# A change to a kernel

A Trainium2 kernel in raw Bass. Each change is traced through the code before it is run; then its result is given, and at the end why.

## The inputs

From the reference program:

~~~python
D_MODEL = 2048
BATCH = 1
SEQ = 256
DEPTH = 1
CHUNK = 64
PLE_DIM = 256
DN_HEADS = 16
DN_HEAD_DIM = 128
DN_WIDTH = DN_HEADS * DN_HEAD_DIM
SHORT_CONV = 4
CONV_CH = D_MODEL
CONV_KERNEL = 31
N_BRANCHES = 2
EPS = 1e-6
IN_SIZES = (3 * DN_WIDTH,
            DN_WIDTH,
            DN_HEADS,
            DN_HEADS,
            2 * CONV_CH,
            CONV_CH,
            N_BRANCHES * D_MODEL)
IN_COLS = sum(IN_SIZES)
N_HEADS = 16
QK_NOPE_DIM = 128
ROPE_DIM = 64
V_HEAD_DIM = 128
Q_LORA_RANK = 512
KV_LORA_RANK = 512
MLA_WIDTH = N_HEADS * V_HEAD_DIM
CONV_WIDTH = D_MODEL
CONV_K = 3
ROPE_THETA = 10000.0
RMS_EPS = 1e-6
BLOCK_Q = 128
IN_SPLIT = [
    Q_LORA_RANK,
    KV_LORA_RANK,
    ROPE_DIM,
    MLA_WIDTH,
    CONV_WIDTH,
    CONV_WIDTH,
    CONV_WIDTH,
    CONV_WIDTH,
    D_MODEL,
    D_MODEL,
]
IN_TOTAL = sum(IN_SPLIT)
_drawn_inputs = setup_inputs
def setup_inputs(seed=0):
    out = dict(first_inputs(seed))
    for name, value in second_inputs(seed + 1).items():
        if name != "x":
            out[name + "_2"] = value
    return out
def setup_inputs(seed=0):
    import zlib
    import numpy as np
    out = dict(_drawn_inputs(seed))
    spreads = {}
    factors = {'b_gate': 8.0,
     'b_dw': 2.892,
     'ln_b': 6.536,
     'pre_norm_g_2': 2.822,
     'q_a_norm_g_2': 8.0,
     'kv_a_norm_g_2': 8.0,
     'post_norm_g_2': 5.432}
    for name, (base, spread) in spreads.items():
        noise = np.random.default_rng([zlib.crc32(name.encode()), seed]).standard_normal(out[name].shape)
        drawn = base * np.exp(spread * noise) if base else spread * noise
        out[name] = __import__('jax').numpy.asarray(drawn.astype(out[name].dtype))
    for name, factor in factors.items():
        out[name] = (out[name] * factor).astype(out[name].dtype)
    return out
~~~

## The kernel

This version passes the check below. Parts that the changes do not touch are left out, as marked.

~~~python
from contextlib import ExitStack
import concourse.bass as bass
from concourse import mybir
ALU = mybir.AluOpType
ACT = mybir.ActivationFunctionType
AX = mybir.AxisListType
F32 = mybir.dt.float32
F32R = mybir.dt.float32r
I32 = mybir.dt.int32
P = 128
TOK = 256
TT = TOK // P
D = 2048
KT = D // P
NB = 512
NJ = D // NB
CT = NB // P
# ... lines 18 to 22 left out
LEAD = 3
LO_CREDIT = 2 * RAW
EPS = 1e-6
ROW_BYTES = 512
OWN_BYTES = 49 * 1024
HEADS, DK = 16, 128
# ... lines 29 to 73 left out
R_DW, R_BDW, R_LNG, R_LNB, R_GPRE, R_GPRE2, R_CW2, R_SC = 0, 31, 32, 33, 34, 35, 36, 40
N_ROWS = R_SC + 3 * SHORT
SQ_X, SQ_LN, SQ_MIX, SQ_PLE, SQ_PLE1, SQ_X2, SQ_OUT, SQ_OUT1 = range(1, 9)
RSTD_X, RSTD_LN, RSTD_MIX, RSTD_PLE, RSTD_PLE1, RSTD_X2, RSTD_QA, RSTD_KV, RSTD_OUT, RSTD_OUT1 = range(1, 11)
OP_HT, OP_X1, OP_H2, OP_LAT = 0, NJ, 2 * NJ, 3 * NJ
OP_M, OP_ATTN, OP_Y = 0, NJ, 2 * NJ
ROWS_X = TT
ROWS_PLE = ROWS_X + TT * NJ
# ... lines 82 to 90 stand in the diff
TR_GAINS, TR_NARROW, TR_ROWS = range(1, 4)
SMALL_DECAYS, SMALL_SUM, SMALL_MEAN, SMALL_RSTD, SMALL_P = range(1, 6)
ROW_SLOT = P // KT
# ... lines 94 to 110 left out
        self.kn, self.hn, self.bn = len(halves), sum(n for n, _ in halves), blocks
# ... lines 112 to 150 left out
def op_bank(base, j):
    return 2 * ((j + (base == OP_X1)) % 2)
class Chain:
    def __init__(self, eng, sem):
        self.eng, self.sem, self.n = eng, sem, 0
# ... lines 156 to 158 left out
    def wait(self, lag=0):
        if self.n > lag:
            self.eng.wait_ge(self.sem, self.n - lag)
    def link(self, ins):
        self.inc(ins)
        self.wait()
# ... lines 165 to 173 left out
def build_layer(nc, t, out):
    PH, HALVES = plan()
    ctx = ExitStack()
    sems = {}
    def sem(name):
        if name not in sems:
            sems[name] = ctx.enter_context(nc.semaphore(name))
        return sems[name]
    def sb(name, shape, dt=F32, stack=ctx):
        return stack.enter_context(nc.sbuf_tensor(name, shape, dt))
# ... lines 184 to 203 left out
    with ctx:
        ident = sb("ident", [P, P])
# ... lines 206 to 213 left out
        pc = sb("pc", [P, KT, N_ROWS])
        pc2 = sb("pc2", [P, N_ROWS2])
        lnh = sb("lnh", [P, KT, 2])
        neg_half = sb("neg_half", [P, 1])
# ... lines 218 to 225 left out
        stat = sb("stat", [P, 64])
# ... lines 227 to 299 left out
        with ExitStack() as st:
            s1 = lambda n, shape, dt=F32: sb(n, shape, dt, st)
            mix = s1("mix", [P, TT, D])
# ... lines 303 to 307 left out
            r2h, r2l = s1("r2h", [P, KT, TOK], F32R), s1("r2l", [P, KT, TOK], F32R)
# ... lines 309 to 336 left out
        with ExitStack() as st:
# ... lines 338 to 340 left out
            thz = s1("thz", [P, TT, NB])
            assert nc.sbuf_base <= own_end
        outst, x2r, gpost2 = thm, thc, gpost
# ... lines 344 to 348 left out
        acc = ctx.enter_context(nc.psum_tensor("acc", [P, 2, TT, NB], F32))
        X = ctx.enter_context(nc.psum_tensor("aux", [P, 4, NB], F32))
        landed = [sem(f"raw_landed{i}") for i in range(RAW)]
        hi_ready, lo_ready, w_used = sem("hi_ready"), sem("lo_ready"), sem("w_used")
        acc_free = [sem("acc0_free"), sem("acc1_free")]
        def used(ph, hl, i=0):
            return HL + ph.h0 + hl + 1 + i * ph.hn
        def freed(ph, bl, i=0):
            return 2 * ((ph.b0 + bl) // 2) + 2 + i * ph.bn
        block = ctx.enter_context(nc.Block())
        @block.sync
        def _(sp):
# ... lines 361 to 378 left out
            def place(r, n):
                slot, at = divmod(r * KT, P)
# ... lines 381 to 439 left out
            for x in range(TT):
                for j in range(NJ):
                    js = slice(j * NB, (j + 1) * NB)
                    sp.wait_ge(sem("out_ready"), NJ * x + j + 1)
                    sp.dma_start(tok(out[0])[:, x, js], outst[:, x, js]).then_inc(sem("out_done"), 16)
            sp.wait_ge(sem("out_done"), 16 * TT * NJ)
        @block.gpsimd
        def _(pool):
            c = Chain(pool, sem("pool_order"))
            g = nc.gpsimd
            c.link(g.memset(ident[:], 0.0))
            c.link(g.affine_select(out=ident[:], in_=ident[:], compare_op=ALU.not_equal, fill=1.0, base=0,
                                   pattern=[[-1, P]], channel_multiplier=1))
            pool.sem_inc(sem("mask_ready"), 1)
            c.link(g.memset(neg_half[:], -0.5))
            def rsqrt(dst, src, scale, ready, value, post=None, half=None, square=None):
                pool.wait_ge(ready, value)
                n = src.shape[-1]
                c.link(g.tensor_scalar(dst, src, scale, EPS, ALU.mult, ALU.add))
                c.link(g.tensor_tensor(dst, dst, neg_half[:, 0:1].to_broadcast([P, n]), ALU.pow))
                if post is not None:
                    c.link(g.tensor_scalar(dst, dst, post, None, ALU.mult))
                if half is not None:
# ... lines 463 to 468 stand in the diff
            pool.dma_start(inv_f[:], t["inv_freq"][0].partition_broadcast(P)).then_inc(sem("small_landed"), 16)
            with nc.allow_non_contiguous_dma(reason="256 positions"):
# ... lines 471 to 486 left out
            pool.sem_inc(sem("mask_ready"), 1)
# ... lines 488 to 506 left out
            pool.sem_inc(sem("mask_ready"), 1)
            def read_quarters(land, src, landed):
                for q in range(P // TURN):
                    pool.dma_start(land[q * TURN:(q + 1) * TURN].rearrange("p (m c) -> p m c", c=P),
                                   src[:, q * P:(q + 1) * P].rearrange("(m t) c -> t m c", t=TURN)).then_inc(landed, 16)
            def turn(src, land, n):
                pool.dma_start(tok(turn_dram), src).then_inc(sem("turn_out"), 16)
# ... lines 514 to 549 left out
            rsqrt(var[:], var[:], 1.0 / PARTS, sem("square_ready"), SQ_LN)
# ... lines 551 to 641 left out
            def load_gate(kind, j, n):
                src = gate_dram[kind, bass.ds(j, 1)].rearrange("a p n -> p (a n)")
                pool.dma_start(gth[n].rearrange("p t n -> p (t n)"), src).then_inc(sem(f"tile_landed{n}"), 16)
# ... lines 645 to 674 left out
            for j in range(NJ):
                if j >= 2:
                    pool.wait_ge(sem("op_ready"), j - 1)
# ... lines 678 to 685 stand in the diff
            c.link(g.memset(amask[:], 0.0))
            for at in (0, 2 * P):
                m = amask[:, at:at + P]
                c.link(g.affine_select(out=m, in_=m, compare_op=ALU.is_ge, fill=-1e30, base=0, pattern=[[-1, P]], channel_multiplier=1))
            pool.sem_inc(sem("mask_ready"), 1)
            rsqrt(stat[:, 48:50], stat[:, 44:46], 1.0 / LORA, acc_free[0], freed(PH["QA"], 0))
            rsqrt(stat[:, 50:52], stat[:, 46:48], 1.0 / LORA, acc_free[1], freed(PH["KVA"], 0))
            pool.sem_inc(sem("ost_free"), 1)
            pool.sem_inc(sem("ct_free"), 1)
# ... lines 695 to 703 left out
            for i in range(NJ):
# ... lines 705 to 709 left out
                pool.sem_inc(sem("ost_free"), 1)
                pool.wait_ge(acc_free[1], freed(PH["FC"], 5, i))
                turn(cg[:], turn_land, 2 * i + 1 + TURNS_FC)
                pool.wait_ge(acc_free[1], freed(PH["FC"], 7, i))
# ... lines 714 to 720 left out
                pool.sem_inc(sem("ct_free"), 1)
# ... lines 722 to 726 left out
            pool.dma_start(gpost2[:], t["post_norm_g_2"].partition_broadcast(P)).then_inc(sem("gains_landed"), 16)
            pool.wait_ge(sem("cT_out"), 32 * NJ)
            for q in range(NJ):
                reload(cT_dram, (r2h, r2l), PH["FZ"], 0, q)
            for j in range(NJ - 1):
                pool.wait_ge(sem("m_ready"), OP_Y + j + 1)
# ... lines 733 to 740 stand in the diff
            A = nc.scalar.activation
            def split(h, i=0, hn=0, kn=0):
# ... lines 743 to 746 left out
                act.wait_ge(w_used, h + 1 + i * hn)
                nc.scalar.copy(w_hi[:, h % HL, 0:n], raw[:, k % RAW, x * HALF:x * HALF + n]).then_inc(hi_ready, 1)
            def ahead(ph, hl, i=0):
                split(ph.h0 + hl + LEAD, i, ph.hn, ph.kn)
            def sig(ins, name, value):
                ins.then_inc(sem(name), 1)
                act.wait_ge(sem(name), value)
# ... lines 754 to 756 left out
            def x_scaled(q):
                A(xt[:, 0, q * NB:(q + 1) * NB], xt[:, 0, q * NB:(q + 1) * NB], ACT.Copy, scale=stat[:, 2:3]).then_inc(sem("xn0_ready"), 1)
            def stationary_hi(dst, kt, bank, scale_col, tr_sem, tr_value, hi_sem, hi_value):
                act.wait_ge(tr_sem, tr_value)
                c.inc(A(dst[:, kt], X[:, bank, 0:TOK], ACT.Copy, scale=scale_col[0]))
                sig(A(dst[:, kt + 1], X[:, bank, TOK:2 * TOK], ACT.Copy, scale=scale_col[1]), hi_sem, hi_value)
            def x_hi(m):
                stationary_hi(r1h, 2 * m, m % 4, [pc[:, 2 * m + q, R_GPRE:R_GPRE + 1] for q in range(2)],
                              sem("xT_tr"), m + 1, "op_hi", 2 * OP_HT + m + 1)
            act.wait_ge(sem("rstd_ready"), RSTD_X)
# ... lines 767 to 774 left out
            def decays_softplus():
# ... lines 776 to 780 left out
                act.sem_inc(sem("table_ready"), 1)
            def decays_exp():
# ... lines 783 to 786 left out
                act.sem_inc(sem("table_ready"), 1)
# ... lines 788 to 883 left out
            def own(ph, hl, i, first):
                for n, (evac, _, pad, (_, conv_end), silu, back) in enumerate(OWN_FIRST if first else OWN):
                    if hl == back + 1 and n < 2:
# ... lines 887 to 892 left out
                        squares = cy[:].rearrange("p h n -> p (h n)")
# ... lines 894 to 1064 left out
            def evac_square(dst, ssq, scratch, ph, bl, i, scale=lambda x: 1.0):
                s = (ph.b0 + bl) % 2
                act.wait_ge(w_used, used(ph, 8 * bl + 7, i))
                for x in range(TT):
                    c.link(A(dst(x), acc[:, s, x], ACT.Copy, scale=scale(x)))
                for x in range(TT):
                    A(scratch(x), dst(x), ACT.Square, accum_out=ssq(x)).then_inc(acc_free[s], 1)
                act.wait_ge(acc_free[s], freed(ph, bl, i))
# ... lines 1073 to 1086 left out
            def stationary_block(dst, j, base, scale=lambda kt: 1.0):
                act.wait_ge(sem("op_tr"), base - OP_X1 + j + 1)
                bank0 = op_bank(base, j)
                for q in range(2):
                    for a in range(2):
                        kt = CT * j + 2 * q + a
                        ins = A(dst[:, kt], X[:, bank0 + q, a * TOK:(a + 1) * TOK], ACT.Copy, scale=scale(kt))
                        if a == 0:
                            c.inc(ins)
                    sig(ins, "op_hi", 2 * (base + j) + q + 1)
            def projected(n):
                act.wait_ge(w_used, used(PH["PLEP"], 2 * n + 1))
# ... lines 1099 to 1101 left out
                for x in range(TT):
                    nc.scalar.copy(e[:, x, 2 * n * NB:(2 * n + 1) * NB], acc[:, n, x]).then_inc(acc_free[n], 1)
            ph = PH["PLEP"]
            for hl in range(ph.hn):
# ... lines 1106 to 1108 left out
                if hl == 3:
                    stationary_block(r1h, 0, OP_X1)
                    projected(1)
            ph = PH["PLEG"]
            def ple_gate(j):
                half_tanh(pth, j % 2, used(ph, 8 * j + 7), "tanh_ready")
            def ple_squares(j):
                act.wait_ge(sem("ple_gated"), j + 1)
                for x in range(TT):
                    sig(A(pth[:, x], e[:, x, j * NB:(j + 1) * NB], ACT.Square, accum_out=stat[:, 24 + NJ * x + j:25 + NJ * x + j]),
# ... lines 1119 to 1125 stand in the diff
                if at_block(hl, 0) is not None:
                    ple_gate(at_block(hl, 0))
# ... lines 1128 to 1172 stand in the diff
                        sig(A(pth[:, x], mix[:, x, j * NB:(j + 1) * NB], ACT.Square, accum_out=stat[:, 32 + NJ * x + j:33 + NJ * x + j]),
                            "row_sq", ROWS_PLE + 2 * j + x + 1)
            ahead(PH["KR"], 0)
            act.wait_ge(sem("once_landed"), LANDED_X2_OUT)
            act.wait_ge(sem("rstd_ready"), RSTD_X2)
            latent(PH["QA"], qa_t, 44)
            gain = lambda kt: pc2[:, kt:kt + 1]
            for hl in range(PH["KVA"].hn):
                ahead(PH["KVA"], hl)
                if hl == 4:
                    stationary_block(r1h, 0, OP_LAT, gain)
# ... lines 1184 to 1186 left out
            def heads_evac(dst, bl, i, n=NB):
                act.wait_ge(w_used, used(ph, 2 * bl + 1, i))
                for x in range(TT):
                    nc.scalar.copy(dst(x), acc[:, bl % 2, x, 0:n]).then_inc(acc_free[bl % 2], 1)
# ... lines 1191 to 1194 left out
            for i in range(ph.iters):
                for hl in range(ph.hn):
# ... lines 1197 to 1219 left out
                    if hl == 16:
                        act.wait_ge(w_used, used(ph, 15, i))
                        for x in range(TT):
                            A(cg[:, x], acc[:, 0, x], ACT.Copy, scale=rstd2(x)).then_inc(acc_free[0], 1)
# ... lines 1224 to 1235 left out
            def z_tanh2(j):
                if j:
                    act.wait_ge(acc_free[1 - j % 2], freed(PH["FZ"], j - 1))
# ... lines 1239 to 1254 left out
            for hl in range(ph.hn):
                ahead(ph, hl)
# ... lines 1257 to 1264 stand in the diff
                if hl == 2:
                    turned_hi(r1h, yT, NJ - 2, OP_Y, 2 * (NJ - 1))
                    merged_hi(r1h, NJ - 1, OP_Y, MTR_Y + 1)
# ... lines 1268 to 1280 stand in the diff
            V = nc.vector
            TC2 = TT * GH
            def sig(ins, name, value):
                ins.then_inc(sem(name), 1)
                dve.wait_ge(sem(name), value)
# ... lines 1286 to 1292 left out
            def ahead(ph, hl, i=0):
                split(ph.h0 + hl + LEAD, i, ph.hn)
# ... lines 1295 to 1308 left out
            def gated(dst, tanh, s, done, free):
                dve.wait_ge(w_used, done)
                for x in range(TT):
                    V.scalar_tensor_tensor(dst(x), tanh(x), 1.0, acc[:, s, x], ALU.add, ALU.mult).then_inc(acc_free[s], 1)
                dve.wait_ge(acc_free[s], free)
            dve.sem_inc(lo_ready, LO_CREDIT)
            c.inc(V.memset(upad[:, :, 0:TAPS - 1], 0.0))
            c.wait()
            dve.sem_inc(sem("conv_done"), 1)
# ... lines 1318 to 1323 left out
            sig(V.tensor_tensor(stat[:, 0:2], stat[:, 40:42], stat[:, 42:44], ALU.add), "square_ready", SQ_X)
# ... lines 1325 to 1367 left out
            dve.wait_ge(sem("rstd_ready"), RSTD_X)
# ... lines 1369 to 1553 left out
            def delta(hl, dv):
# ... lines 1555 to 1601 left out
                def v_silu(x):
                    dve.wait_ge(sem("cth_ready"), dv(3, 3))
                    at = slice(x * P, (x + 1) * P)
# ... lines 1605 to 1659 left out
                    sig(V.tensor_copy(var[:], X[:, 0:TT, TOK]), "square_ready", SQ_LN)
                if hl == 4:
                    dve.wait_ge(sem("rstd_ready"), RSTD_LN)
# ... lines 1663 to 1734 left out
            def mix_gain(j):
                js = slice(j * NB, (j + 1) * NB)
# ... lines 1737 to 1752 left out
            squares = lambda k: stat[:, k:k + TT * NJ].rearrange("p (t j) -> p t j", t=TT)
            dve.wait_ge(acc_free[1], freed(ph, NJ - 1))
            sig(V.tensor_reduce(stat[:, 4:6], squares(16), AX.X, ALU.add), "square_ready", SQ_MIX)
# ... lines 1756 to 1760 left out
            def residual(j):
                js = slice(j * NB, (j + 1) * NB)
                dve.wait_ge(sem(f"tile_landed{j % 2}"), 64 + 16 * (j // 2 + 1))
                c.inc(V.scalar_tensor_tensor(mix[:, 0, js], mix[:, 0, js], stat[:, 6:7], xres[:, j % 2, 0], ALU.mult, ALU.add))
                sig(V.scalar_tensor_tensor(mix[:, 1, js], mix[:, 1, js], stat[:, 7:8], xres[:, j % 2, 1], ALU.mult, ALU.add), "op_ready", j + 1)
# ... lines 1766 to 1768 left out
            for hl in range(ph.hn):
                ahead(ph, hl)
                if hl == 1:
                    dve.wait_ge(sem("rstd_ready"), RSTD_MIX)
# ... lines 1773 to 1778 left out
            def ple(j):
                js = slice(j * NB, (j + 1) * NB)
                dve.wait_ge(sem("tanh_ready"), TANH_PLE + j + 1)
                for x in range(TT):
                    V.scalar_tensor_tensor(e[:, x, js], pth[:, x], 1.0, e[:, x, js], ALU.add, ALU.mult).then_inc(acc_free[j % 2], 1)
                dve.wait_ge(acc_free[j % 2], freed(ph, j))
                dve.sem_inc(sem("ple_gated"), 1)
            gained = lambda j: e[:, :, j * NB:(j + 1) * NB] if j < NJ - 1 else xres[:, 0]
            def ple_gain(j):
# ... lines 1788 to 1794 stand in the diff
                if hl in (0, 1, 3):
                    x1_lo((hl + 3) // 2)
# ... lines 1797 to 1801 left out
            last = slice((NJ - 1) * NB, NJ * NB)
            def ple_last(x):
                if x == 0:
                    dve.wait_ge(sem("tile0_act"), TILE0_TANH)
                else:
                    dve.wait_ge(sem("tanh_ready"), TANH_PLE + NJ)
                V.scalar_tensor_tensor(e[:, x, last], pth[:, x], 1.0, e[:, x, last], ALU.add, ALU.mult).then_inc(acc_free[1], 1)
                dve.wait_ge(acc_free[1], freed(ph, NJ - 1) - (TT - 1) + x)
                dve.sem_inc(sem("tile0_dve") if x == 0 else sem("ple_gated"), 1)
            def last_gain(x):
# ... lines 1812 to 1856 stand in the diff
                c.inc(V.tensor_tensor(t1, x1, cos, ALU.mult))
                c.link(V.tensor_tensor(t2, x2, sin, ALU.mult))
# ... lines 1859 to 1861 left out
                c.link(V.tensor_tensor(dst[..., ROPE // 2:], t1, t2, ALU.add))
            def scaled(tile, at, rstd_value, value):
                dve.wait_ge(sem("rstd_ready"), rstd_value)
# ... lines 1865 to 1878 stand in the diff
            ahead(PH["KR"], 0)
            dve.wait_ge(sem("once_landed"), LANDED_X2_OUT)
            dve.wait_ge(w_used, used(PH["KR"], 0))
            sig(V.tensor_copy(krT[0:ROPE], X[0:ROPE, 3, 0:TOK]), "once_ready", ONCE_KR)
            for hl in range(PH["KVA"].hn):
                ahead(PH["KVA"], hl)
                if hl == 1:
                    dve.wait_ge(sem("kr_tr"), 1)
                    dve.wait_ge(sem("rstd_ready"), RSTD_X2)
# ... lines 1888 to 1903 left out
            def conv_branch(i):
                c.link(turned(zsT, turn_land, 2 * i + 2 + TURNS_FC))
                c.link(V.scalar_tensor_tensor(flat(c3), flat(zsT), 0.5, flat(c3), ALU.mult, ALU.mult))
                dve.sem_inc(sem("c_ready"), 1)
# ... lines 1908 to 1994 left out
            def gated_attn(j):
                js = slice(j * NB, (j + 1) * NB)
                gated(lambda x: thm[:, x, js], lambda x: thm[:, x, js], j % 2, used(PH["YM"], 8 * j + 7), freed(PH["YM"], j))
            def merge2(j):
                js = slice(j * NB, (j + 1) * NB)
# ... lines 2000 to 2019 left out
            def out_gain(j):
                js = slice(j * NB, (j + 1) * NB)
                dve.wait_ge(acc_free[j % 2], freed(PH["OUT"], j))
                c.link(V.tensor_tensor(outst[:, :, js], outst[:, :, js], rep(gpost2[:, js], TT), ALU.mult))
            dve.wait_ge(sem("gains_landed"), 48)
            for hl in range(ph.hn):
# ... lines 2026 to 2032 left out
                if hl == 2:
                    turned_lo(r1h, r1l, yT, NJ - 2, OP_Y)
# ... lines 2035 to 2058 stand in the diff
            r1, r2 = (r1h, r1l), (r2h, r2l)
            def gemm(ph, hl, i, ops, kt0, bl, start, stop, n=NB, off=0, kts=2):
                h, b = ph.h0 + hl, ph.b0 + bl
# ... lines 2062 to 2065 left out
                for k in range(kts):
                    at = slice(k * NB + off, k * NB + off + n)
                    for x in range(TT):
                        xs_ = slice(x * P, (x + 1) * P)
                        for m, (a, w) in enumerate(((ops[0], w_hi), (ops[0], w_lo), (ops[1], w_hi))):
                            ins = T.matmul(acc[:, s, x, 0:n], a[:, kt0 + k, xs_], w[:, h % HL, at],
                                           start=start and k == 0 and m == 0, stop=stop and k == kts - 1 and m == 2)
                ins.then_inc(w_used, 1)
# ... lines 2074 to 2076 left out
            def gemm_channels(ph, hl, i, ops, kt0, bl, start, stop):
# ... lines 2078 to 2082 left out
                for k in range(2):
                    for a in range(CT):
                        at = slice(k * NB + a * P, k * NB + (a + 1) * P)
# ... lines 2086 to 2088 left out
                ins.then_inc(w_used, 1)
            def half_tile(ph, hl, x, ops):
                bl, q = divmod(hl, 8)
                h, s = ph.h0 + hl, (ph.b0 + bl) % 2
                if x == 0:
                    pe.wait_ge(lo_ready, LO_CREDIT + h + 1)
                    if q == 0:
                        pe.wait_ge(acc_free[s], 2 * ((ph.b0 + bl) // 2))
                for k in range(2):
                    at = slice(k * NB, (k + 1) * NB)
                    for m, (a, w) in enumerate(((ops[0], w_hi), (ops[0], w_lo), (ops[1], w_hi))):
                        ins = T.matmul(acc[:, s, x], a[:, 2 * q + k, x * P:(x + 1) * P], w[:, h % HL, at],
                                       start=q == 0 and k == 0 and m == 0, stop=q == 7 and k == 1 and m == 2)
                if x == TT - 1:
                    ins.then_inc(w_used, 1)
                return ins
# ... lines 2105 to 2122 left out
            def cols(tile):
# ... lines 2124 to 2135 left out
                    pe.wait_ge(sem("op_lo"), 2 * OP_HT + m - 3)
# ... lines 2137 to 2147 left out
            def log_decays():
                pe.wait_ge(sem("mask_ready"), MASK_TRI)
                pe.wait_ge(sem("prep_ready"), PREP_GLOG)
                for x in range(TT):
                    T.matmul(X[:, 3, 64 + x * HEADS:64 + (x + 1) * HEADS], tri_incl[:], glog[:, x], start=True, stop=True)
                    T.matmul(X[:, 3, 96 + x * HEADS:96 + (x + 1) * HEADS], same[:], glog[:, x], start=True, stop=True)
                    for n in range(2):
                        at = 128 + (2 * x + n) * HEADS
# ... lines 2156 to 2164 left out
                pe.wait_ge(sem("op_lo"), 2 * OP_HT + hl + 1)
# ... lines 2166 to 2232 left out
            def delta(hl, dv, i=None):
# ... lines 2234 to 2266 left out
                if hl in (11, 13):
# ... lines 2268 to 2271 left out
                    for h in range(GH):
                        at = h * TOK + x * P
# ... lines 2274 to 2357 left out
            def merged_tr(tile, j, base):
                pe.wait_ge(sem("m_ready"), base + j + 1)
                channels_first(cols(tile), 0).then_inc(sem("m_tr"), 1)
# ... lines 2361 to 2377 left out
            def operand_tr(tile, base, j):
                pe.wait_ge(sem("op_ready"), base - OP_X1 + j + 1)
                if j >= 2:
                    pe.wait_ge(sem("op_lo"), 2 * (base + j - 1))
                channels_first(lambda x, a: tile[:, x, j * NB + a * P:j * NB + (a + 1) * P], op_bank(base, j)).then_inc(sem("op_tr"), 1)
            def x1_tr(j):
                if j < 2:
                    pe.wait_ge(acc_free[j], freed(PH["PLEP"], j))
# ... lines 2386 to 2388 left out
            for hl in range(ph.hn):
# ... lines 2390 to 2393 left out
                for s, dst in ((1, lambda x: X[:, op_bank(OP_X1, n) + x]), (0, lambda x: acc[:, n, x])):
                    for x in range(TT):
                        for m, (a, w) in enumerate(((pTh, w_hi), (pTh, w_lo), (pTl, w_hi))):
                            ins = T.matmul(dst(x), a[:, kt, x * P:(x + 1) * P], w[:, (ph.h0 + hl) % HL, s * NB:(s + 1) * NB],
                                           start=kt == 0 and m == 0, stop=kt == 1 and m == 2)
                ins.then_inc(w_used, 1)
# ... lines 2400 to 2438 stand in the diff
                model_half(ph, hl, 0, r2)
                if hl == 0:
                    pe.wait_ge(sem("once_ready"), ONCE_KR)
                    narrow_tr(krT[:], ROPE, 3).then_inc(sem("kr_tr"), 1)
                if hl == 2:
                    pe.wait_ge(sem("once_ready"), ONCE_KR_SCALED)
                    for x in range(TT):
                        ins = T.transpose(X[:, 3, x * P:(x + 1) * P], qr[:, x, 0:2].rearrange("p a n -> p (a n)"), ident[:])
                    ins.then_inc(sem("kr_tr"), 1)
                if hl == 3:
                    pe.wait_ge(sem("op_ready"), OP_LAT - OP_X1 + 1)
                    channels_first(cols(qa_t), 0).then_inc(sem("op_tr"), 1)
            ph = PH["FC"]
            for i in range(ph.iters):
                for hl in range(ph.hn):
                    if hl < 8:
                        if i == 0:
                            pe.wait_ge(sem("op_lo"), 2 * OP_LAT + (2 if hl < 4 else 4))
# ... lines 2457 to 2472 left out
                    if hl == 11:
                        pe.wait_ge(acc_free[0], freed(ph, 2, i))
# ... lines 2475 to 2485 left out
                    if hl == 23:
                        pe.wait_ge(sem("pT_ready"), i + 1)
                        pe.wait_ge(acc_free[1], freed(ph, 3, i))
# ... lines 2489 to 2494 left out
                    if hl == 2 and i == 0:
                        pe.wait_ge(sem("op_ready"), OP_LAT - OP_X1 + 2)
                        pe.wait_ge(sem("once_ready"), ONCE_KRT)
                        channels_first(cols(kva_t), 2).then_inc(sem("op_tr"), 1)
# ... lines 2499 to 2507 left out
            for hl in range(ph.hn):
                model_half(ph, hl, 0, r2)
# ... lines 2510 to 2518 left out
            for hl in range(ph.hn):
                if hl < 8:
# ... lines 2521 to 2534 stand in the diff
_INS = ["x", "p", "g_pre", "w_in", "b_gate", "w_conv_qkv", "a_log", "dt_bias", "g_dn_out", "w_dw", "b_dw", "ln_g", "ln_b",
        "w_br_a", "w_br_b", "w_out", "g_post", "w_ple_gate", "w_ple_proj", "g_ple", "positions_2", "pre_norm_g_2", "w_in_2",
        "q_a_norm_g_2", "w_q_b_2", "kv_a_norm_g_2", "w_kv_b_2", "conv_w_2", "w_o_mla_2", "w_o_conv_2", "w_out_2", "post_norm_g_2"]
def kernel(**inputs):
# ... lines 2539 to 2543 left out
    PERMUTED = [*[(name, 0, NJ - 1) for name in ("w_br_a", "w_br_b", "w_o_mla_2", "w_o_conv_2", "b_gate")], ("b_gate", D, NJ - 1),
                *[("w_in", C_GATE + at, NJ - 1) for at in (0, D)], *[("w_in_2", at, NJ - 1) for at in (C2_GM, C2_GC)],
# ... lines 2546 to 2548 left out
        for at in range(first, first + blocks * NB, NB):
# ... lines 2550 to 2563 left out
~~~

## The check

Each version is built for the chip and then run in the instruction-level simulator with its race detector on. The run must end, and the outputs must be finite and agree with the reference within bounds. A version can fail by a data race, a semaphore race, a deadlock, NaN or inf, wrong values, a read of memory that it has not written, or a refusal by the build. The simulator fills memory that was never written with NaN and refuses most reads of bytes that still belong to an earlier tile.

## Change 1, to the kernel above

~~~diff
--- before.py
+++ after.py
@@ -82,9 +82,11 @@
 TANH_ZB, TANH_Z, TANH_PLE, TANH_ZC, TANH_ZM = 0, NJ, 2 * NJ, 3 * NJ, 4 * NJ
 ONCE_TAPS, ONCE_RDIAG, ONCE_P_LO, ONCE_KR, ONCE_KR_SCALED, ONCE_KRT = range(1, 7)
 LANDED_P, LANDED_X2_OUT, LANDED_X2 = 16, 32, 48
-TILE0_DONE, TILE0_TR = range(1, 3)
-TILE0_TANH, TILE0_HI = 1, 1
-TILE0_GATED, TILE0_READY, TILE0_LO = 1, 2, 2
+SKEW = 4
+TILE0_DONE, TILE0_TR = 1, 2
+TILE0_TANH, TILE0_HI = 1, 2
+TILE0_GATED, TILE0_READY, TILE0_LO = 1, 2, 3
+OUT_SQ = 16
 MASK_IDENT, MASK_TRI, MASK_LVL, MASK_CAUSAL = range(1, 5)
 PREP_GPRE, PREP_NARROW, PREP_BA, PREP_PC, PREP_GLOG, PREP_KEND, PREP_ANGLE = range(1, 8)
 TABLE_SOFTPLUS, TABLE_EXP, TABLE_KEND, TABLE_SIN = range(1, 5)
@@ -463,6 +465,10 @@
                     c.inc(g.tensor_scalar(half, dst, 0.5, None, ALU.mult))
                     c.link(g.tensor_tensor(square, dst, dst, ALU.mult))
                 pool.sem_inc(sem("rstd_ready"), 1)
+            def inverse_root(dst, src, value):
+                pool.wait_ge(sem("square_ready"), value)
+                c.link(g.tensor_tensor(dst, src, neg_half[:, 0:1], ALU.pow))
+                pool.sem_inc(sem("rstd_ready"), 1)
             rsqrt(stat[:, 2:4], stat[:, 0:2], 1.0 / D, sem("square_ready"), SQ_X)
             pool.dma_start(ba_const[:, 0, :], t["a_log"][0].partition_broadcast(P)).then_inc(sem("small_landed"), 16)
             pool.dma_start(ba_const[:, 1, :], t["dt_bias"][0].partition_broadcast(P)).then_inc(sem("small_landed"), 16)
@@ -678,8 +684,8 @@
                 pool.dma_start(xres[:, j % 2], tok(t["x"][0])[:, :, j * NB:(j + 1) * NB]).then_inc(sem(f"tile_landed{j % 2}"), 16)
                 if j == 1:
                     rsqrt(stat[:, 6:8], stat[:, 4:6], 1.0 / D, sem("square_ready"), SQ_MIX)
-            rsqrt(stat[:, 10:11], stat[:, 8:9], 0.25 / D, sem("square_ready"), SQ_PLE)
-            rsqrt(stat[:, 11:12], stat[:, 9:10], 0.25 / D, sem("square_ready"), SQ_PLE1)
+            inverse_root(stat[:, 10:11], stat[:, 8:9], SQ_PLE)
+            inverse_root(stat[:, 11:12], stat[:, 9:10], SQ_PLE1)
             pool.wait_ge(sem("op_ready"), OP_H2 - OP_X1 + NJ)
             pool.dma_start(tok(x2_dram), mix[:]).then_inc(sem("once_landed"), 16)
             rsqrt(stat[:, 14:16], stat[:, 12:14], 1.0 / D, sem("square_ready"), SQ_X2, half=stat[:, 40:42], square=stat[:, 42:44])
@@ -733,8 +739,8 @@
                 turn(thz[:], oin[:, 0].rearrange("p t n -> p (t n)"), TURNS_YC + j + 1)
             pool.wait_ge(sem("m_ready"), OP_Y + NJ)
             pool.dma_start(x2r[:], tok(x2_dram)).then_inc(sem("once_landed"), 16)
-            rsqrt(stat[:, 62:63], stat[:, 60:61], 1.0 / D, sem("square_ready"), SQ_OUT)
-            rsqrt(stat[:, 63:64], stat[:, 61:62], 1.0 / D, sem("square_ready"), SQ_OUT1)
+            inverse_root(stat[:, 62:63], stat[:, 60:61], SQ_OUT)
+            inverse_root(stat[:, 63:64], stat[:, 61:62], SQ_OUT1)
         @block.scalar
         def _(act):
             c = Chain(act, sem("act_order"))
@@ -1119,7 +1125,7 @@
                         "row_sq", ROWS_X + 2 * j + x + 1)
             act.wait_ge(sem("p_hi"), 1)
             for hl in range(ph.hn):
-                if hl < ph.hn - 1:
+                if hl < ph.hn - LEAD:
                     ahead(ph, hl)
                 if hl in (0, 1, 3):
                     stationary_block(r1h, (hl + 3) // 2, OP_X1)
@@ -1128,45 +1134,54 @@
                 if at_block(hl, 1) is not None:
                     ple_squares(at_block(hl, 1))
             js = slice((NJ - 1) * NB, NJ * NB)
-            for x in range(TT):
+            def last_tanh(x):
                 if x == 0:
                     act.wait_ge(sem("tile0_pe"), TILE0_DONE)
                 else:
                     act.wait_ge(w_used, used(ph, ph.hn - 1))
                 A(pth[:, x], acc[:, 1, x], ACT.Tanh, scale=0.5).then_inc(sem("tile0_act") if x == 0 else sem("tanh_ready"), 1)
-            for x in range(TT):
+            def last_square(x):
                 if x == 0:
                     act.wait_ge(sem("tile0_dve"), TILE0_GATED)
                 else:
                     act.wait_ge(sem("ple_gated"), NJ)
                 sig(A(pth[:, x], e[:, x, js], ACT.Square, accum_out=stat[:, 27 + NJ * x:28 + NJ * x]), "row_sq", ROWS_PLE - TT + x + 1)
-            def first_hi(x):
+            def tile_hi(x, j):
                 if x == 0:
-                    act.wait_ge(sem("tile0_pe"), TILE0_TR)
+                    act.wait_ge(sem("tile0_pe"), TILE0_TR + j)
                 else:
-                    act.wait_ge(sem("op_tr"), OP_H2 - OP_X1 + 1)
-                for kt in range(CT):
-                    cols = slice(x * P, (x + 1) * P)
-                    ins = A(r2h[:, kt, cols], X[:, kt // 2, kt % 2 * TOK + x * P:kt % 2 * TOK + (x + 1) * P], ACT.Copy, scale=pc[:, kt, R_GPRE2:R_GPRE2 + 1])
-                    if kt % 2 == 0:
+                    act.wait_ge(sem("op_tr"), OP_H2 - OP_X1 + j + 1)
+                for a in range(CT):
+                    kt, at = CT * j + a, a % 2 * TOK + x * P
+                    ins = A(r2h[:, kt, x * P:(x + 1) * P], X[:, op_bank(OP_H2, j) + a // 2, at:at + P], ACT.Copy, scale=pc[:, kt, R_GPRE2:R_GPRE2 + 1])
+                    if a % 2 == 0:
                         c.inc(ins)
                     elif x == 0:
-                        sig(ins, "tile0_act", TILE0_TANH + kt // 2 + 1)
+                        sig(ins, "tile0_act", TILE0_HI + 2 * j + a // 2)
                     else:
-                        sig(ins, "op_hi", 2 * OP_H2 + kt // 2 + 1)
-            first_hi(0)
+                        sig(ins, "op_hi", 2 * (OP_H2 + j) + a // 2 + 1)
+            last_tanh(0)
+            last_square(0)
+            ahead(ph, ph.hn - 3)
+            ahead(ph, ph.hn - 2)
+            last_tanh(1)
+            tile_hi(0, 0)
+            last_square(1)
             ahead(ph, ph.hn - 1)
-            first_hi(1)
+            tile_hi(0, 1)
+            ahead(PH["QA"], 0)
+            tile_hi(1, 0)
+            tile_hi(1, 1)
             gain2 = lambda kt: pc[:, kt, R_GPRE2:R_GPRE2 + 1]
             rstd2 = lambda x: stat[:, 14 + x:15 + x]
             half_rstd2 = lambda x: stat[:, 40 + x:41 + x]
             def latent(ph, tile, at):
                 evac_square(lambda x: tile[:, x], lambda x: stat[:, at + x:at + x + 1],
                             lambda x: ost[:, x].rearrange("p h d -> p (h d)"), ph, 0, 0, rstd2)
-            for hl in range(PH["QA"].hn):
+            for hl in range(1, PH["QA"].hn):
                 ahead(PH["QA"], hl)
-                if hl in (0, 2, 3):
-                    stationary_block(r2h, max(1, hl), OP_H2, gain2)
+                if hl in (2, 4):
+                    stationary_block(r2h, 1 + hl // 2, OP_H2, gain2)
                 if 3 <= hl < 3 + NJ:
                     j = hl - 3
                     for x in range(TT):
@@ -1257,8 +1272,9 @@
                 if at_block(hl, 7) is not None and hl < ph.hn - 1:
                     turned_hi(r1h, yT, at_block(hl, 7), OP_Y, NJ - 1 + at_block(hl, 7) + 1)
             ph = PH["OUT"]
+            out_part = lambda x, j: stat[:, OUT_SQ + NJ * x + j:OUT_SQ + NJ * x + j + 1]
             def out_block(j):
-                evac_square(lambda x: outst[:, x, j * NB:(j + 1) * NB], lambda x: stat[:, 52 + NJ * x + j:53 + NJ * x + j],
+                evac_square(lambda x: outst[:, x, j * NB:(j + 1) * NB], lambda x: out_part(x, j),
                             lambda x: thz[:, x], ph, j, 0)
             for hl in range(ph.hn):
                 ahead(ph, hl)
@@ -1268,13 +1284,11 @@
                 if at_block(hl, 0) is not None:
                     out_block(at_block(hl, 0))
             for x in range(TT):
-                js = slice((NJ - 1) * NB, NJ * NB)
                 if x == 0:
                     act.wait_ge(sem("out_tile0"), 1)
                 else:
                     act.wait_ge(w_used, used(ph, ph.hn - 1))
-                c.link(nc.scalar.copy(outst[:, x, js], acc[:, 1, x]))
-                A(thz[:, x], outst[:, x, js], ACT.Square, accum_out=stat[:, 51 + NJ * (x + 1):52 + NJ * (x + 1)]).then_inc(acc_free[1], 1)
+                A(thz[:, x], acc[:, 1, x], ACT.Square, accum_out=out_part(x, NJ - 1)).then_inc(sem("out_sq"), 1)
         @block.vector
         def _(dve):
             c = Chain(dve, sem("dve_order"))
@@ -1788,7 +1802,7 @@
                 js = slice(j * NB, (j + 1) * NB)
                 c.link(V.tensor_tensor(gained(j), e[:, :, js], rep(gple[:, js], TT), ALU.mult))
             for hl in range(ph.hn):
-                if hl < ph.hn - 1:
+                if hl < ph.hn - LEAD:
                     ahead(ph, hl)
                 if hl < 2:
                     residual(hl + 2)
@@ -1812,45 +1826,53 @@
                 c.link(V.tensor_tensor(xres[:, 0, x], e[:, x, last], gple[:, last], ALU.mult))
             def row_sum(x):
                 dve.wait_ge(sem("row_sq"), ROWS_PLE - TT + x + 1)
-                sig(V.tensor_reduce(stat[:, 8 + x:9 + x], squares(24)[:, x:x + 1], AX.X, ALU.add), "square_ready", SQ_PLE + x)
+                total = stat[:, 8 + x:9 + x]
+                c.link(V.tensor_reduce(total, squares(24)[:, x:x + 1], AX.X, ALU.add))
+                sig(V.tensor_scalar(total, total, 0.25 / D, EPS, ALU.mult, ALU.add), "square_ready", SQ_PLE + x)
             def x2_part(x, j):
                 js = slice(j * NB, (j + 1) * NB)
                 return V.scalar_tensor_tensor(mix[:, x, js], gained(j)[:, x], stat[:, 10 + x:11 + x], mix[:, x, js], ALU.mult, ALU.add)
             def x2_block(j):
                 c.inc(x2_part(0, j))
                 sig(x2_part(1, j), "op_ready", OP_H2 - OP_X1 + j + 1)
-            def first_lo(x):
-                for kt in range(CT):
-                    if kt % 2 == 0:
+            def tile_lo(x, j):
+                for a in range(CT):
+                    if a % 2 == 0:
                         if x == 0:
-                            dve.wait_ge(sem("tile0_act"), TILE0_TANH + kt // 2 + 1)
+                            dve.wait_ge(sem("tile0_act"), TILE0_HI + 2 * j + a // 2)
                         else:
-                            dve.wait_ge(sem("op_hi"), 2 * OP_H2 + kt // 2 + 1)
-                    cols = slice(x * P, (x + 1) * P)
-                    ins = V.scalar_tensor_tensor(r2l[:, kt, cols], X[:, kt // 2, kt % 2 * TOK + x * P:kt % 2 * TOK + (x + 1) * P],
+                            dve.wait_ge(sem("op_hi"), 2 * (OP_H2 + j) + a // 2 + 1)
+                    kt, at, cols = CT * j + a, a % 2 * TOK + x * P, slice(x * P, (x + 1) * P)
+                    ins = V.scalar_tensor_tensor(r2l[:, kt, cols], X[:, op_bank(OP_H2, j) + a // 2, at:at + P],
                                                  pc[:, kt, R_GPRE2:R_GPRE2 + 1], r2h[:, kt, cols].bitcast(F32), ALU.mult, ALU.subtract)
-                    if kt % 2 == 0:
+                    if a % 2 == 0:
                         c.inc(ins)
                     elif x == 0:
-                        sig(ins, "tile0_dve", TILE0_LO + kt // 2 + 1)
+                        sig(ins, "tile0_dve", TILE0_LO + 3 * j + a // 2)
                     else:
-                        sig(ins, "op_lo", 2 * OP_H2 + kt // 2 + 1)
+                        sig(ins, "op_lo", 2 * (OP_H2 + j) + a // 2 + 1)
             def h2_lo(j):
                 lo_block(r2h, r2l, j, lambda kt: pc[:, kt, R_GPRE2:R_GPRE2 + 1], OP_H2)
             ple_last(0)
             last_gain(0)
             row_sum(0)
-            ple_last(1)
             dve.wait_ge(sem("rstd_ready"), RSTD_PLE)
             sig(x2_part(0, 0), "tile0_dve", TILE0_READY)
+            ahead(ph, ph.hn - 3)
+            tile_lo(0, 0)
+            ple_last(1)
+            sig(x2_part(0, 1), "tile0_dve", TILE0_READY + 3)
+            ahead(ph, ph.hn - 2)
             last_gain(1)
             row_sum(1)
-            first_lo(0)
+            tile_lo(0, 1)
+            ahead(ph, ph.hn - 1)
             dve.wait_ge(sem("rstd_ready"), RSTD_PLE1)
             sig(x2_part(1, 0), "op_ready", OP_H2 - OP_X1 + 1)
-            x2_block(1)
-            first_lo(1)
-            ahead(ph, ph.hn - 1)
+            sig(x2_part(1, 1), "op_ready", OP_H2 - OP_X1 + 2)
+            ahead(PH["QA"], 0)
+            tile_lo(1, 0)
+            tile_lo(1, 1)
             rstd2 = lambda x: stat[:, 14 + x:15 + x]
             rstd2_squared = lambda x: stat[:, 42 + x:43 + x]
             def rope(x1, x2, dst, cos, sin, t1, t2):
@@ -1865,14 +1887,13 @@
                 c.inc(V.tensor_scalar(tile[:, 0], tile[:, 0], stat[:, at:at + 1], None, ALU.mult))
                 sig(V.tensor_scalar(tile[:, 1], tile[:, 1], stat[:, at + 1:at + 2], None, ALU.mult), "op_ready", OP_LAT - OP_X1 + value)
             gain = lambda kt: pc2[:, kt:kt + 1]
-            for hl in range(PH["QA"].hn):
+            x2_block(2)
+            for hl in range(1, PH["QA"].hn):
                 ahead(PH["QA"], hl)
-                if hl == 0:
-                    h2_lo(1)
-                if hl < 2:
-                    x2_block(2 + hl)
-                if hl in (2, 3):
-                    h2_lo(hl)
+                if hl == 1:
+                    x2_block(3)
+                if hl in (2, 4):
+                    h2_lo(1 + hl // 2)
                 if hl == 7:
                     dve.wait_ge(sem("row_sq"), ROWS_PLE + TT * NJ)
                     sig(V.tensor_reduce(stat[:, 12:14], squares(32), AX.X, ALU.add), "square_ready", SQ_X2)
@@ -2035,24 +2056,26 @@
                     merged_lo(r1h, r1l, NJ - 1, OP_Y)
             def last_gain(x):
                 js = slice((NJ - 1) * NB, NJ * NB)
-                dve.wait_ge(acc_free[1], freed(ph, NJ - 1) - (TT - 1) + x)
-                sig(V.tensor_reduce(stat[:, 60 + x:61 + x], squares(52)[:, x:x + 1], AX.X, ALU.add), "square_ready", SQ_OUT + x)
-                c.link(V.tensor_tensor(outst[:, x, js], outst[:, x, js], gpost2[:, js], ALU.mult))
+                if x == 0:
+                    dve.wait_ge(sem("out_tile0"), 1)
+                else:
+                    dve.wait_ge(w_used, used(ph, ph.hn - 1))
+                at, total = OUT_SQ + NJ * x, stat[:, 60 + x:61 + x]
+                c.link(V.tensor_tensor(outst[:, x, js], acc[:, 1, x], gpost2[:, js], ALU.mult))
+                dve.wait_ge(sem("out_sq"), x + 1)
+                c.link(V.tensor_reduce(total, stat[:, at:at + NJ], AX.X, ALU.add))
+                sig(V.tensor_scalar(total, total, 1.0 / D, EPS, ALU.mult, ALU.add), "square_ready", SQ_OUT + x)
             def finished(x, j):
                 js = slice(j * NB, (j + 1) * NB)
                 sig(V.scalar_tensor_tensor(outst[:, x, js], outst[:, x, js], stat[:, 62 + x:63 + x], x2r[:, x, js], ALU.mult, ALU.add),
                     "out_ready", NJ * x + j + 1)
-            last_gain(0)
-            dve.wait_ge(sem("rstd_ready"), RSTD_OUT)
+            dve.wait_ge(acc_free[0], freed(ph, NJ - 2))
             dve.wait_ge(sem("once_landed"), LANDED_X2)
-            for j in range(2):
-                finished(0, j)
-            last_gain(1)
-            for j in range(2, NJ):
-                finished(0, j)
-            dve.wait_ge(sem("rstd_ready"), RSTD_OUT1)
-            for j in range(NJ):
-                finished(1, j)
+            for x in range(TT):
+                last_gain(x)
+                dve.wait_ge(sem("rstd_ready"), RSTD_OUT + x)
+                for j in range(NJ):
+                    finished(x, j)
         @block.tensor
         def _(pe):
             T = nc.tensor
@@ -2400,39 +2423,46 @@
                 if hl == 2:
                     x1_tr(0)
             ph = PH["PLEG"]
-            for hl in range(ph.hn - 2):
+            for hl in range(ph.hn - SKEW):
                 if hl < 8:
                     pe.wait_ge(sem("op_lo"), 2 * OP_X1 + hl + 1)
                 model_half(ph, hl, 0, r1)
                 if hl in (0, 1, 3):
                     x1_tr((hl + 3) // 2)
             for x in range(TT):
-                for hl in (ph.hn - 2, ph.hn - 1):
+                for hl in range(ph.hn - SKEW, ph.hn):
                     ins = half_tile(ph, hl, x, r1)
                 if x == 0:
                     ins.then_inc(sem("tile0_pe"), 1)
-            def first_tr(x):
+            def tile_tr(x, j):
                 for a in range(CT):
-                    ins = T.transpose(X[:, a // 2, a % 2 * TOK + x * P:a % 2 * TOK + (x + 1) * P], mix[:, x, a * P:(a + 1) * P], ident[:])
+                    at = a % 2 * TOK + x * P
+                    ins = T.transpose(X[:, op_bank(OP_H2, j) + a // 2, at:at + P], mix[:, x, j * NB + a * P:j * NB + (a + 1) * P], ident[:])
                 return ins
             ph = PH["QA"]
             pe.wait_ge(sem("tile0_dve"), TILE0_READY)
-            first_tr(0).then_inc(sem("tile0_pe"), 1)
-            pe.wait_ge(sem("tile0_dve"), TILE0_LO + 1)
+            tile_tr(0, 0).then_inc(sem("tile0_pe"), 1)
+            pe.wait_ge(sem("tile0_dve"), TILE0_LO)
             half_tile(ph, 0, 0, r2)
-            pe.wait_ge(sem("op_ready"), OP_H2 - OP_X1 + 1)
-            first_tr(1).then_inc(sem("op_tr"), 1)
-            pe.wait_ge(sem("tile0_dve"), TILE0_LO + 2)
+            pe.wait_ge(sem("tile0_dve"), TILE0_READY + 3)
+            tile_tr(0, 1).then_inc(sem("tile0_pe"), 1)
             half_tile(ph, 1, 0, r2)
-            operand_tr(mix, OP_H2, 1)
-            for hl in range(2):
+            for hl in (2, 3):
+                pe.wait_ge(sem("tile0_dve"), TILE0_LO + 1 + hl)
+                half_tile(ph, hl, 0, r2)
+            for j in range(2):
+                pe.wait_ge(sem("op_ready"), OP_H2 - OP_X1 + j + 1)
+                tile_tr(1, j).then_inc(sem("op_tr"), 1)
+            for hl in range(SKEW):
                 pe.wait_ge(sem("op_lo"), 2 * OP_H2 + hl + 1)
                 half_tile(ph, hl, 1, r2)
-            for hl in range(2, ph.hn):
+                if hl == 1:
+                    operand_tr(mix, OP_H2, 2)
+            for hl in range(SKEW, ph.hn):
                 pe.wait_ge(sem("op_lo"), 2 * OP_H2 + hl + 1)
                 model_half(ph, hl, 0, r2)
-                if hl in (2, 3):
-                    operand_tr(mix, OP_H2, hl)
+                if hl == SKEW:
+                    operand_tr(mix, OP_H2, 3)
             narrow(PH["KR"], r2, ROPE, 3)
             ph = PH["KVA"]
             for hl in range(ph.hn):
@@ -2521,14 +2551,14 @@
                     pe.wait_ge(sem(f"operand_landed{hl // 2}"), 96)
                 model_half(ph, hl, 0, r2)
             ph = PH["OUT"]
-            for hl in range(ph.hn - 2):
+            for hl in range(ph.hn - SKEW):
                 if hl < 8:
                     pe.wait_ge(sem("m_lo"), 2 * OP_Y + hl + 1)
                 model_half(ph, hl, 0, r1)
                 if hl == 1:
                     merged_tr(thz, NJ - 1, OP_Y)
             for x in range(TT):
-                for hl in (ph.hn - 2, ph.hn - 1):
+                for hl in range(ph.hn - SKEW, ph.hn):
                     ins = half_tile(ph, hl, x, r1)
                 if x == 0:
                     ins.then_inc(sem("out_tile0"), 1)
~~~

### Trace

1. The hunks in order.
- Constants: `SKEW = 4`, `TILE0_HI` 2, `TILE0_LO` 3, `OUT_SQ = 16`; they index `tile0_pe`, `tile0_act`, `tile0_dve` and `stat` columns 16 to 23.
- Pool: new `inverse_root` (pow only), used on `stat` 8..11 and 60..63; `square_ready`, `rstd_ready`.
- ACT, PLEG tail: the last three `ahead` calls move; `tile_hi(x, j)` reads `X` banks `op_bank(OP_H2, j) + a // 2` and writes `r2h`; the QA loop starts at 1.
- ACT, OUT: sums of squares move to `out_part`; the last block is squared straight from `acc[:, 1, x]` and increments the new `out_sq` instead of `acc_free[1]`.
- DVE, PLEG tail: `row_sum` gains scale and `EPS`; `tile_lo(x, j)`; new order; `x2_block(2)` moves out of the QA loop.
- DVE, OUT: `last_gain` reads `acc[:, 1, x]` itself and waits on `out_tile0`, `w_used`, `out_sq`; a new wait on `acc_free[0]`.
- PE: four skewed halves in PLEG and OUT, `tile_tr(x, j)`, reordered QA head.

2. `inverse_root`. Is the scale still applied? DVE now runs `tensor_scalar(total, total, 0.25 / D, EPS, ...)` after a `c.link` on the reduce, and that instruction carries the `square_ready` increment. One increment per row remains, so `SQ_PLE`, `SQ_PLE1`, `SQ_OUT` and `SQ_OUT1` keep their values. The operands are `[P, 1]` in SBUF, legal for Pool, and `neg_half` is written by the linked `memset`. The arithmetic is unchanged.

3. Counts on the `tile0` semaphores.
- `tile0_pe`: PLEG tile 0 gives 1, `tile_tr(0, 0)` 2, `tile_tr(0, 1)` 3. ACT waits for `TILE0_TR + j`, which is 2 and 3.
- `tile0_act`: tanh gives 1, `tile_hi(0, 0)` gives 2 and 3, `tile_hi(0, 1)` gives 4 and 5. `tile_lo` waits for `2 + 2j + a // 2`, the same numbers.
- `tile0_dve`: gated 1, `x2_part(0, 0)` 2, `tile_lo(0, 0)` 3 and 4, `x2_part(0, 1)` 5, `tile_lo(0, 1)` 6 and 7. PE waits for 2, 3, 5, then `TILE0_LO + 1 + hl` = 6 and 7. Half 1 needs 4 and comes after the wait for 5.
All three agree with their waits.

4. Does the new order deadlock? PE's `half_tile(ph, hl, 0, r1)` for hl = hn-4..hn-1 waits on `lo_ready` up to half hn-1. With `LEAD = 3`, `ahead(ph, hn-4)` splits exactly that half, and it still runs because `hl < ph.hn - LEAD` includes hn-4. The printed `split` waits for `w_used >= h + 1`, while `used` is `HL + h0 + hl + 1`. So `ahead(ph, hn-3)` waits for the use of half hn-HL. The value of `HL` is left out and is not guessed. In the skewed tail `w_used` rises only on the x = 1 pass, which PE issues with no further wait. So `ahead(ph, hn-3..hn-1)` wait at most on PLEG halves that PE finishes unaided, for HL >= 3. `ahead(PH["QA"], 0)` splits QA half 3 and stands before `tile_hi(1, 0)`. It needs the use of PLEG half hn+3-HL, and four halves live at once already demand HL >= 4. PE's `half_tile(ph, 3, 0, r2)` needs that split from DVE, where it follows `x2_part(1, 1)`. That chain needs `rstd_ready` at `RSTD_PLE1`, hence `last_square(1)`, which ACT issues before `tile_hi(0, 1)`. No cycle shows in the printed lines.

5. `X` banks in the QA head. `op_bank(OP_H2, 0)` is 0 and `op_bank(OP_H2, 1)` is 2. Could `tile_tr(1, 0)` write banks 0 and 1 while tile 0 is still read from them? It follows PE's wait for `tile0_dve >= 7`, which comes after every `tile_lo(0, j)` and, through `tile0_act`, after every `tile_hi(0, j)`. ACT and DVE on one bank pair: `tile_lo` reads bank `a // 2` only after ACT's signal for that bank, and ACT has then moved to the next one. `operand_tr(mix, OP_H2, 2)` rewrites banks 0 and 1 after `op_lo >= 2 * (OP_H2 + 1)`, the end of `tile_lo(1, 0)`. Block 3 waits for `2 * (OP_H2 + 2)`, the end of `tile_lo(1, 1)`. These waits close the bank question for the pairs above.

6. `stat` 16..23 reused. The old contents, `squares(16)`, were reduced at `SQ_MIX`, many handshakes earlier. `out_part(x, j)` is column 16 + 4x + j; `evac_square` writes j = 0..2 and the tail writes j = 3. DVE reads `stat[:, at:at + NJ]` after `acc_free[0] >= freed(ph, NJ - 2)` and `out_sq >= x + 1`. Blocks 0 and 1 rest on the `out_gain` waits, whose calls are left out. Nothing printed shows a stale column.

7. The removed `acc_free[1]` increments of the last OUT block. The wait that went with them, `freed(ph, NJ - 1) - (TT - 1) + x`, is removed too, and no printed line later waits for that count.

8. The last OUT block. `acc` is `[P, 2, TT, NB]` in fp32, so `acc[:, 1, x]` is 512 values, one whole 2 KiB bank: bank 2 of the tensor for x = 0, bank 3 for x = 1, on all 128 partitions. For x = 0:
- ACT: `act.wait_ge(sem("out_tile0"), 1)`, then `A(thz[:, x], acc[:, 1, x], ACT.Square, ...)`.
- DVE: `dve.wait_ge(sem("out_tile0"), 1)`, then `V.tensor_tensor(outst[:, x, js], acc[:, 1, x], gpost2[:, js], ALU.mult)`.
The operand is legal, one PSUM input and one SBUF input. Is one read ordered after the other? `dve.wait_ge(sem("out_sq"), x + 1)` stands after the DVE read, so it orders only the reduce. DVE's earlier waits, `acc_free[0]` and `once_landed`, concern block 2 and a DMA. ACT waits directly on no semaphore that DVE raises between `out_block(2)` and the square. Both engines are released by the same increment and read the same bank. For x = 1 both wait on `used(ph, ph.hn - 1)`; DVE arrives later, behind `finished(0, j)`, but no semaphore ties it to ACT's read, since `out_sq >= 1` covers only x = 0. The Trainium skill, "PSUM — Partial Sum Buffer", states that two engines on one bank and quadrant at once raise a collision error, a ScalarE read against a VectorE read included, and that colliding readers mostly get wrong data. Before the change only ACT read this bank. This is an unordered pair of accesses to one PSUM bank.

9. PE against those reads. While both read bank 2, PE accumulates the x = 1 halves into `acc[:, 1, 1]`, a different bank. `ple_last(0)` reads `pth` and `e`, not `acc`, so the PLEG tail has a single reader.

10. Weighing. The counts, banks and scales of steps 2 to 7 hold on the printed lines, and no space grows. The one fault found is step 8: it is missing order by construction on every schedule, and for x = 0 the common release makes real overlap likely. The remaining doubt is whether the detector treats two reads as a conflict; a bank conflict counts as a data race in the check. The forecast is a failure by a PSUM bank conflict on `acc[:, 1, 0]` at the end of the OUT phase.

Verdict before the run: it fails with a data race (chance of passing: 17 in 100).

### Result

The version failed with a data race.

~~~text
PsumBankConflict: PSUM bank conflict (core 0): Activation READ(acc) and the earlier DVE READ(acc) both use PSUM bank 2, partitions 0-31, and nothing orders them: the earlier instruction is DVE instruction #2169 and engine Activation is only synchronized with DVE instructions through #2168.
Prior Instruction I-8614 : DVE TensorTensor wait:S[out_tile0]>=1 out=[dt.float32@thm_set+1536:[[4096, 128], [1, 512]]] in=[dt.float32@acc_set+1024:[[2048, 128], [1, 512]], dt.float32@gpost_set+1536:[[2048, 128], [1, 512]]] op=AluOpType.mult  update:S[dve_order]++1
Current Instruction I-4938 : ACT Activation wait:S[out_tile0]>=1 out=[dt.float32@thz_set:[[1024, 128], [1, 512]], dt.float32@stat_set+19:[[64, 128], [1, 1]]] in=[dt.float32@acc_set+1024:[[2048, 128], [1, 512]], 0, 1, 0] func=ActivationFunctionType.Square  update:S[out_sq]++1
~~~

## Trying a fix

Step 8 found this fault: Activation I-4938 and DVE I-8614 both wait only for `out_tile0` and read `acc` in bank 2. The `out_sq` wait must precede DVE's read. Inside `last_gain`, moving that wait covers x = 1 too.

~~~diff
--- before.py
+++ after.py
@@ -2062,6 +2062,6 @@
                     dve.wait_ge(w_used, used(ph, ph.hn - 1))
                 at, total = OUT_SQ + NJ * x, stat[:, 60 + x:61 + x]
+                dve.wait_ge(sem("out_sq"), x + 1)
                 c.link(V.tensor_tensor(outst[:, x, js], acc[:, 1, x], gpost2[:, js], ALU.mult))
-                dve.wait_ge(sem("out_sq"), x + 1)
                 c.link(V.tensor_reduce(total, stat[:, at:at + NJ], AX.X, ALU.add))
                 sig(V.tensor_scalar(total, total, 1.0 / D, EPS, ALU.mult, ALU.add), "square_ready", SQ_OUT + x)
~~~

The square carries the `out_sq` increment, so DVE's product now follows ACT's read of the same bank for each x. No count, space or arithmetic changes. ACT needs nothing from DVE before either square, so the moved wait closes no cycle. The bank pairs of the `X` head that step 5 traces are ordered by printed waits. The remaining risk is a fault in left-out lines that the first stop hid, such as another reader of a reused buffer; it weighs little. Chance of passing: 88 in 100.

The patched version passed the check.

The run confirms the cure in the simulator (not run on a chip); it tests no x = 1 fault alone. The overlap of square and multiply is given up. "must precede" is too strong: ACT could wait for DVE's read instead. "ACT needs nothing from DVE before either square" is false: PE's halves wait for `lo_ready`, which DVE's splits raise. The body of that split and its calls in the OUT loop stand in left-out lines; the moved wait comes after that loop, and the patched run ended without a deadlock.

## Why change 1 failed

The deciding rule, in the message and in the Trainium skill, "PSUM — Partial Sum Buffer", is that two engines must be ordered on one bank and quadrant, reads against reads included. Before the change ACT alone read this bank in the tail, and DVE multiplied the SBUF copy in `outst`. By that page a chip would be harmed too wherever the two reads overlap, since overlapping readers raise a collision error and mostly get wrong data.

On a chip. The fault is real there wherever the two reads overlap (not run on a chip).

The trace in hindsight. Step 8 decided it. The result settles the doubt in step 10: the detector counts two reads of one bank as a conflict. The unordered x = 1 pair on bank 3 is not reported by the message; the patched version orders it through `out_sq >= 2`. Step 4 rested on the unprinted `HL` and on DVE's `split`, whose body is left out. Step 6 rested on `at_block`, whose definition is left out, and sent blocks 0 and 1 to the left-out `out_gain` calls; the printed `acc_free[0]` wait covers those blocks too if `out_block` runs in order, since `evac_square` makes ACT wait for each block's squares before the next. The patched version keeps those lines unchanged, so in the simulator they neither deadlock nor race.

To carry over. When a change drops a PSUM-to-SBUF copy and lets a second engine read the accumulator directly, check that, where the two readers share a bank and a quadrant, one is ordered after the other's completion, directly or through other waits. A shared wait on the matmul's semaphore orders both readers after PE but not against each other on the bank.
